# A change to a kernel

A Trainium2 kernel in raw Bass. Each change is traced through the code before it is run; then its result is given, and at the end why.

## The inputs

From the reference program:

~~~python
D_MODEL = 1024
BATCH = 1
SEQ = 1024
DEPTH = 1
DEC_BATCH = 1
DEC_SEQ = 32
PAST_LEN = 128
CHUNK = 64
D_POOL = 512
N_POOL_GROUPS = 4
POOL_GROUP = D_POOL // N_POOL_GROUPS
POOL_WINDOWS = (2, 4, 8, 16)
POOL_HIST = max(POOL_WINDOWS) - 1
D_CONV = 512
CONV_WIDTH = 31
CONV_HIST = CONV_WIDTH - 1
N_EXPERT_GROUPS = 4
EXPERTS_PER_GROUP = 8
TOP_K_INNER = 2
D_EXPERT = 256
IN_COLS = D_POOL + 2 * D_CONV + 2 * D_MODEL
RMS_EPS = 1e-6
LN_EPS = 1e-5
kernel_name = "gated_pool_conformer_hiermoe_stream"
_drawn_inputs = setup_inputs
def setup_inputs(seed: int = 0) -> dict:
    key = jax.random.key(seed)
    ks = jax.random.split(key, 24)
    n = lambda k, s, sc: jax.random.normal(k, s, jnp.float32) * sc
    G, E, F = N_EXPERT_GROUPS, EXPERTS_PER_GROUP, D_EXPERT
    return {
        'x_prompt': n(ks[0], (BATCH, SEQ, D_MODEL), 1.0),
        'x_sample': n(ks[1], (DEC_BATCH, DEC_SEQ, D_MODEL), 1.0),
        'state_pool': n(ks[2], (DEPTH, DEC_BATCH, POOL_HIST, D_POOL), 1.0),
        'state_conv': n(ks[3], (DEPTH, DEC_BATCH, CONV_HIST, D_CONV), 0.5),
        'g_mix': 1.0 + n(ks[4], (DEPTH, D_MODEL), 0.05),
        'w_in': n(ks[5], (DEPTH, D_MODEL, IN_COLS), D_MODEL ** -0.5),
        'w_pool_grp': n(ks[6], (DEPTH, N_POOL_GROUPS, POOL_GROUP, POOL_GROUP), POOL_GROUP ** -0.5),
        'pool_scale': 1.0 + n(ks[7], (DEPTH, D_POOL), 0.1),
        'w_pool_out': n(ks[8], (DEPTH, D_POOL, D_MODEL), D_POOL ** -0.5),
        'w_dw': n(ks[9], (DEPTH, CONV_WIDTH, D_CONV), CONV_WIDTH ** -0.5),
        'b_dw': n(ks[10], (DEPTH, D_CONV), 0.02),
        'ln_g': 1.0 + n(ks[11], (DEPTH, D_CONV), 0.05),
        'ln_b': n(ks[12], (DEPTH, D_CONV), 0.02),
        'w_conv_out': n(ks[13], (DEPTH, D_CONV, D_MODEL), D_CONV ** -0.5),
        'w_out': n(ks[14], (DEPTH, D_MODEL, D_MODEL), D_MODEL ** -0.5),
        'g_ffn': 1.0 + n(ks[15], (DEPTH, D_MODEL), 0.05),
        'w_rg': n(ks[16], (DEPTH, D_MODEL, G), D_MODEL ** -0.5),
        'b_rg': n(ks[17], (DEPTH, G), 0.01),
        'w_re': n(ks[18], (DEPTH, D_MODEL, G * E), D_MODEL ** -0.5),
        'b_re': n(ks[19], (DEPTH, G * E), 0.01),
        'w_gate': n(ks[20], (DEPTH, G, E, D_MODEL, F), D_MODEL ** -0.5),
        'w_up': n(ks[21], (DEPTH, G, E, D_MODEL, F), D_MODEL ** -0.5),
        'w_down': n(ks[22], (DEPTH, G, E, F, D_MODEL), F ** -0.5),
        'g_final': 1.0 + n(ks[23], (D_MODEL,), 0.05),
    }
def setup_inputs(seed=0):
    import zlib
    import numpy as np
    out = dict(_drawn_inputs(seed))
    spreads = {}
    factors = {'ln_b': 4.574, 'b_re': 3.455, 'b_rg': 5.94}
    for name, (base, spread) in spreads.items():
        noise = np.random.default_rng([zlib.crc32(name.encode()), seed]).standard_normal(out[name].shape)
        drawn = base * np.exp(spread * noise) if base else spread * noise
        out[name] = __import__('jax').numpy.asarray(drawn.astype(out[name].dtype))
    for name, factor in factors.items():
        out[name] = (out[name] * factor).astype(out[name].dtype)
    return out
~~~

## The kernel

This version passes the check below. Parts that the changes do not touch are left out, as marked.

~~~python
from contextlib import ExitStack
import concourse.bass as bass
from concourse import mybir
ACT = mybir.ActivationFunctionType
ALU = mybir.AluOpType
AX = mybir.AxisListType
F32 = mybir.dt.float32
F32R = mybir.dt.float32r
BF16 = mybir.dt.bfloat16
U32 = mybir.dt.uint32
I32 = mybir.dt.int32
P = 128
D = 1024
KD = D // P
# ... lines 15 to 38 left out
CAP = 104
# ... lines 40 to 42 left out
WHOLE = 1
PIECES = [slice(c, min(c + 2, KD)) for c in range(WHOLE, KD, 2)]
# ... lines 45 to 52 left out
def build(nc, I, O):
    with ExitStack() as ctx:
# ... lines 55 to 93 left out
        w_raw = [at(f"w_raw{s}", [P, KD, P], F32, a) for s, (a, b) in enumerate(W_AT)]
        w_lo = [at(f"w_lo{s}", [P, KD, P], F32R, a) for s, (a, b) in enumerate(W_AT)]
        w_hi = [at(f"w_hi{s}", [P, KD, P], F32R, b) for s, (a, b) in enumerate(W_AT)]
# ... lines 97 to 121 left out
        wo_raw = [[at(f"wo_raw{h}{q}", [P, 2, 512], F32, o) for q, o in enumerate(WO_AT[h])] for h in range(2)]
        wo_lo = [[at(f"wo_lo{h}{q}", [P, 2, 512], F32R, o) for q, o in enumerate(WO_AT[h])] for h in range(2)]
        wo_hi = [[at(f"wo_hi{h}{q}", [P, 2, 512], F32R, o + 4096) for q, o in enumerate(WO_AT[h])] for h in range(2)]
# ... lines 125 to 199 left out
        Y = [at(f"Y{u}", [P, D], F32, o) for u, o in enumerate((r_uv + 24576, r_uv + 28672, r_s + 4352, r_wo))]
        XT = at("XT", [P, WHOLE, P], F32, r_yp + 24576)
        XT_hi = at("XT_hi", [P, KD - WHOLE, P], F32R, r_yp + 24576 + WHOLE * P * 4)
        XT_lo = at("XT_lo", [P, KD - WHOLE, P], F32R, r_yp + 24576 + KD * P * 4)
        assert 24576 + (2 * KD - WHOLE) * P * 4 <= 32768
# ... lines 205 to 322 left out
        s_prep = sem("s_prep")
        s_tx = sem("s_tx")
        s_xtA = sem("s_xtA")
        s_xtD = sem("s_xtD")
        s_sg = sem("s_sg")
        s_act = sem("s_act")
        s_prod = sem("s_prod")
        s_athi = sem("s_athi")
        s_dnhi = sem("s_dnhi")
        s_dnlo = sem("s_dnlo")
        s_down = sem("s_down")
        s_yA = sem("s_yA")
        s_yD = sem("s_yD")
        s_gc = sem("s_gc")
        s_f1 = sem("s_f1")
        s_gfin = sem("s_gfin")
        s_fq = sem("s_fq")
        s_fs = sem("s_fs")
        s_fr = sem("s_fr")
        s_wd = sem("s_wd")
        s_ps = sem("s_ps")
        s_fa = sem("s_fa")
        s_fo = sem("s_fo")
        s_tri = sem("s_tri")
        s_ct = sem("s_ct")
        s_wl = [sem(f"s_wl{u}") for u in range(WB)]
        s_wn = [sem(f"s_wn{u}") for u in range(WB)]
        s_gh = sem("s_gh")
        s_gl = sem("s_gl")
        s_gp = sem("s_gp")
        s_tact = sem("s_tact")
        s_xg = [sem(f"s_xg{u}") for u in range(4)]
        s_ys = [sem(f"s_ys{u}") for u in range(WB)]
        s_yy = [sem(f"s_yy{t}") for t in range(TILES)]
        s_yf = sem("s_yf")
        w_in_v = I["w_in"][0].rearrange("(k p) m -> p k m", p=P)
        xp = I["x_prompt"][0]
        block = ctx.enter_context(nc.Block())
        def x_rows(t):
            return (xp[t * P:(t + 1) * P, :], P) if t < TILES - 1 else (I["x_sample"][0], LAST)
        def wait(eng, s, v):
            if not isinstance(v, int) or v > 0:
                eng.wait_ge(s, v)
        def groups(eng, step, p):
            for i in range(2):
                for u in range(WB):
                    step(p, i, u)
            with eng.Fori(2, GE // WB - 1) as i:
                for u in range(WB):
                    step(p, i, u)
            for u in range(WB):
                step(p, GE // WB - 1, u)
        def pass_count(eng):
            eng.wait_ge(s_np, 1)
            return eng.value_load(np_i[0:1, 0:1], min_val=1, max_val=PASSES)
        def rounds(eng, one, tail):
            n = one(0)
            with eng.If(n < 2):
                tail(1)
            with eng.If(n > 1):
                with eng.Fori(1, n) as p:
                    one(p)
# ... lines 385 to 390 stand in the diff
            return isinstance(i, int) and i == GE // WB - 1 and u >= WB - 2
        def runs(c, hist):
            a, b = c * CH, (c + 1) * CH
            out = []
            if a < SEQ:
                e = min(b, SEQ)
                out.append((0, hist + a, e - a))
            if b > SEQ:
                s = max(a, SEQ)
                out.append((s - a, 2 * hist + s, b - s))
            return out
        def turned(t, q, n):
            bank = (2 * t if t < 3 else 1 if t == 3 else 6) + q
            return ps[:, bank, :].rearrange("p (k t) -> p k t", k=4)[:, :, 0:n]
        GATE_P = D_POOL + 2 * D_CONV
        GATE_C = GATE_P + D
        PANELS = []
        for j in range(GR):
            PANELS += [("gb", j), ("ga", j), ("u", GR - 1 - j)]
        PANELS += [("gp", 0), ("gp", 1)]
        for j in range(KD - 2):
            PANELS += [("po", j), ("gp", j + 2)]
        PANELS += [("po", KD - 2), ("po", KD - 1)]
        PANELS += [("gc", j) for j in range(KD)] + [("co", j) for j in range(KD)]
        NPAN = len(PANELS)
        AT_PANEL = {p: m for m, p in enumerate(PANELS)}
        FIRST = 3
        def mm_count(m, c):
            return FIRST * c + m + 1 if m < FIRST else 3 * m + c + 1
        def depth(m):
            return GR if PANELS[m][0] in ("po", "co") else KD
        BY_ACT, BY_DVE = ("gb", "u", "gp", "gc"), ("ga", "po", "co")
        ev_A = [(0, 0), (2, 0), (0, 1), (2, 1), (0, 2), (2, 2)]
        ev_A += [(m, c) for m in range(FIRST, NPAN) if PANELS[m][0] in BY_ACT for c in range(CHUNKS)]
        ev_D = [(m, c) for m in range(NPAN) if PANELS[m][0] in BY_DVE for c in range(CHUNKS)]
        EV_A = {p: i + 1 for i, p in enumerate(ev_A)}
        EV_D = {p: i + 1 for i, p in enumerate(ev_D)}
        def wait_evicted(eng, m, c):
            if PANELS[m][0] in BY_ACT:
                eng.wait_ge(s_evA, EV_A[(m, c)])
            else:
                eng.wait_ge(s_evD, EV_D[(m, c)])
        def bank_of(m, c):
            return 3 * (m % 2) + c
        def slot_of(m):
            return m if m <= FIRST else (m - FIRST - 1) % 3
        def slot_before(m):
            return m - 4 if m < 7 else m - 3
        def load_count(m):
            return 1 if m <= FIRST else (m - FIRST - 1) // 3 + 2
        def panel_source(m):
            kind, j = PANELS[m]
            if kind == "po":
                return w_po_v[:, :, j * P:(j + 1) * P]
            if kind == "co":
                return w_co_v[:, :, j * P:(j + 1) * P]
            col = {"u": 0, "ga": D_POOL, "gb": D_POOL + D_CONV, "gp": GATE_P, "gc": GATE_C}[kind] + j * P
            return w_in_v[:, :, col:col + P]
        GRP = [(g, c) for g in reversed(range(GR)) for c in range(CHUNKS)]
        LAST_CO = NPAN - 1
        w_po_v = I["w_pool_out"][0].rearrange("(k p) m -> p k m", p=P)
        w_co_v = I["w_conv_out"][0].rearrange("(k p) m -> p k m", p=P)
# ... lines 453 to 464 left out
        LEFT, RIGHT = slice(0, 512), slice(512, 1024)
# ... lines 466 to 469 left out
        def split_chunks(rows=P):
            return ps[:, 0:2, :].rearrange("p b (c t) -> p (b c) t", c=4)[:, WHOLE:KD, 0:CAP]
# ... lines 472 to 477 left out
        def _(sp):
# ... lines 479 to 489 left out
            for t in range(TILES):
# ... lines 491 to 498 left out
                if t == 5:
                    for q, v in enumerate(("b_dw", "ln_g", "ln_b", "pool_scale")):
# ... lines 501 to 545 left out
            def load(e, it, u, which, wait_used=True):
                parts = ((gate_v, wgu[u][:, 0], s_gp, PAIRS), (up_v, wgu[u][:, 1], s_gp, PAIRS), (down_v, wdn[u][:], s_down, 1))
                for n, (src, dst, s_used, each) in enumerate(parts):
                    if n not in which:
                        continue
                    if wait_used:
                        wait(sp, s_used, (it - WB + 1) * each)
                    s1 = src[e] if isinstance(e, int) else src[bass.ds(e, 1)].rearrange("a p k f -> (a p) k f")
# ... lines 554 to 556 left out
            for n in range(2 * TILES):
# ... lines 558 to 561 left out
                if h == 1 and t >= 2:
                    h2_store(t - 2)
                    for u, part in EARLY_LOADS[t]:
                        sp.wait_ge(s_o, TILES + 3 * u)
                        load(u * E, 0, u, (part,), False)
# ... lines 567 to 572 left out
            for q, of in enumerate(("prompt", "sample")):
# ... lines 574 to 604 left out
            sp.wait_ge(s_tx, n_pass * (2 * GE))
# ... lines 606 to 612 left out
            for i, t in enumerate(TAIL[:-1]):
                store(i, t)
            for h, cols in enumerate((LEFT, RIGHT)):
# ... lines 616 to 620 left out
        def _(pool):
# ... lines 622 to 665 left out
            def x1_times_g(t, h):
                n = P if t < TILES - 1 else LAST
                pool.wait_ge(s_res, h * TILES + t + 1)
                cols = slice(h * 512, (h + 1) * 512)
# ... lines 670 to 726 left out
        def _(act):
            def h_hi_copy(t):
                n = P if t < TILES - 1 else LAST
                act.wait_ge(s_xT, t + 1)
                for q in range(2):
                    a = act.activation(h_hi[:, 4 * q:4 * q + 4, t * P:t * P + n], turned(t, q, n), ACT.Copy)
                a.then_inc(s_hhi, 1)
            def split_hi(m):
                s, K = slot_of(m), depth(m)
                act.wait_ge(s_w[s], 16 * load_count(m))
                act.activation(w_hi[s][:, 0:K], w_raw[s][:, 0:K], ACT.Copy).then_inc(s_whi, 1)
# ... lines 738 to 744 left out
            for t in range(TILES):
# ... lines 746 to 753 left out
                if t == 6:
                    act.wait_ge(s_ident, 2)
                    grow(V, 0, 0, 0, HIST, ACT.Copy)
                if t == 8:
                    grow(U, GR - 1, 2, 0, PH, ACT.Copy)
                    grow(V, 0, 0, 1, HIST, ACT.Copy)
# ... lines 760 to 770 left out
            act.activation(grp_hi[:], grp_raw[:], ACT.Copy).then_inc(s_grphi, 1)
            grow(U, GR - 1, 2, 1, PH, ACT.Copy)
            grow(V, 0, 0, 2, HIST, ACT.Sigmoid)
            grow(U, GR - 1, 2, 2, PH, ACT.Copy)
            def diff_hi(n):
                g = GR - 1 - n
                act.wait_ge(s_diff, n + 1)
                act.activation(d_hi[:, g, :], diff[:], ACT.Copy).then_inc(s_dhi, 1)
            def group_hi(i):
                g, c = GRP[i]
                act.wait_ge(s_grp, i + 1)
                act.activation(y_hi[:, g, c * CH:(c + 1) * CH], ps[:, 6 + i % 2, 0:CH], ACT.Copy,
# ... lines 783 to 786 left out
            def evict(m, c):
# ... lines 788 to 790 left out
                elif kind == "u":
                    grow(U, j, m, c, PH, ACT.Copy)
# ... lines 793 to 800 left out
            def ln_square(p):
                a, w = LN_PIECES[p]
                act.wait_ge(s_cen, p + 1)
                wait(act, s_qsum, p)
                act.activation(ln_sq[:, :, 0:w], C[:, :, a:a + w], ACT.Square).then_inc(s_csq, 1)
            def ln_root(p):
                w = LN_PIECES[p][1]
                act.wait_ge(s_var, p + 1)
                wait(act, s_norm, p)
# ... lines 810 to 819 left out
            def m_hi(j):
                act.wait_ge(s_madd, 3 * (j + 1))
                act.activation(m_parts[:, 0, j], by_tile(j, 0, TILES - 1), ACT.Copy)
                act.activation(m_parts_end[:, 0, j], M[:, j, FULL:T], ACT.Copy).then_inc(s_mhi, 1)
            def wo_split_hi(h, q):
                act.wait_ge(s_wo[h][q], 16)
                act.activation(wo_hi[h][q][:], wo_raw[h][q][:], ACT.Copy).then_inc(s_wohi, 1)
# ... lines 827 to 875 left out
            for c in range(CHUNKS):
                act.wait_ge(s_madd, 3 * (KD - 1) + c + 1)
                a, b = M_TILES[c]
                op = act.activation(m_parts[:, 0, KD - 1, a:b], by_tile(KD - 1, a, b), ACT.Copy)
                if c == CHUNKS - 1:
                    op = act.activation(m_parts_end[:, 0, KD - 1], M[:, KD - 1, FULL:T], ACT.Copy)
                op.then_inc(s_mhi, 1)
            for q in range(4):
                wo_split_hi(1, q)
            def h2_turned(t):
                n = P if t < TILES - 1 else LAST
                act.wait_ge(s_h2T, t + 1)
                wait(act, s_lg, t - 1)
                for q in range(2):
                    src = ps[:, 4 + q, :].rearrange("p (k t) -> p k t", k=4)[:, :, 0:n]
                    a = act.activation(h2T[:, t % 2, 4 * q:4 * q + 4, 0:n], src, ACT.Copy)
                a.then_inc(s_h2c, 1)
            def h2_scaled(t):
                n = P if t < TILES - 1 else LAST
                act.wait_ge(s_xg8, 2 * (t - TILES + 3))
                act.wait_ge(s_rs2, t + 1)
                act.activation(h2[0:n, t % 2, :], h2[0:n, t % 2, :], ACT.Copy, scale=rstd[0:n, t:t + 1]).then_inc(s_h2e, 1)
            def rows_low(q):
                lo, hi = BATCHES[q]
                for k in range(2):
                    act.wait_ge(s_ek, 2 * q + k + 1)
                    act.activation(slot_rows[:, k, lo:hi, 1], Ek[:, k, lo:hi], ACT.Copy, scale=row_lo[:]).then_inc(s_lo, 1)
            for t in range(TILES):
                n = P if t < TILES - 1 else LAST
                if t == TILES - 2:
                    rows_low(0)
                act.wait_ge(s_res, TILES + t + 1)
                wait(act, s_sq2, t)
                act.activation(squares2[0:n, :], x1[0:n, t, :], ACT.Square, accum_out=sumsq[0:n, t:t + 1]).then_inc(s_sq2, 1)
                act.wait_ge(s_sq2, t + 1)
                act.activation(rstd[0:n, t:t + 1], sumsq[0:n, t:t + 1], ACT.Sqrt, scale=1.0 / D,
                               bias=eps_rms[0:n, :]).then_inc(s_std2, 1)
                if t < TILES - 1:
                    h2_turned(t)
                if t == TILES - 2:
                    h2_scaled(t)
            h2_scaled(TILES - 1)
            def gate_hi(it, u, loads, j):
                act.wait_ge(s_wl[u], 32 * loads)
                wait(act, s_gp, (it - 1) * PAIRS + j + 1)
                act.activation(wgu_hi[j][:], wgu[u][:, :, PIECES[j], :], ACT.Copy).then_inc(s_gh, 1)
            act.wait_ge(s_h2st[1], 16 * (TILES // 2))
            act.wait_ge(s_lg, TILES)
            for j in range(PAIRS):
                act.wait_ge(s_wl[0], 32)
                act.activation(wgu_hi[j][:], wgu[0][:, :, PIECES[j], :], ACT.Copy).then_inc(s_gh, 1)
            rows_low(1)
            act.wait_ge(s_sT, 1)
            for q in range(2):
                op = act.activation(ends_out[:, q, :], ps[0:HIST + PH, 4 + 2 * q, :], ACT.Copy)
            op.then_inc(s_sC, 1)
            def exponentials():
                act.wait_ge(s_ra, 1)
                act.activation(dg[:], dg[:], ACT.Exp).then_inc(s_re, 1)
                act.wait_ge(s_ra, 2)
                act.activation(ex[:], ex[:], ACT.Exp).then_inc(s_re, 1)
                act.activation(sumsq[:, 0:1], eps_rms[:], ACT.Silu)
            def x_turned(it):
                act.wait_ge(s_tx, 2 * it + 1)
# ... lines 940 to 945 stand in the diff
                act.wait_ge(s_tact, it + 1)
                if out is AT_hi:
                    wait(act, s_down, it)
                act.activation(out[:, :, 0:CAP], act_turned(u), ACT.Copy).then_inc(s_athi, 1)
            n_pass = []
            def y_out(it, u, uses):
                act.wait_ge(s_down, it + 1)
                wait(act, s_ys[u], 16 * uses)
                if isinstance(it, int) and it == 0:
                    act.wait_ge(s_tail, 64)
                act.activation(Y[u][0:CAP, 0:512], ps[0:CAP, 4 + 2 * (u % 2), :], ACT.Copy).then_inc(s_yA, 1)
            def down_hi(p, i, u, halves):
                act.wait_ge(s_wn[u], 16 * (p * (GE // WB) + i + 1))
                for c in range(KF):
                    op = act.activation(halves[c][:], wdn[u][:, c, :], ACT.Copy)
                op.then_inc(s_dnhi, 1)
            def step(p, i, u):
                it = p * GE + i * WB + u
                b = u % 2
                if last(i, u):
                    act.wait_ge(s_tx, 2 * it + 2)
                    down_hi(p, i, u, end_hi)
                act.wait_ge(s_gp, (it + 1) * PAIRS)
                wait(act, s_prod, it)
                act.activation(sg[0:CAP, :], ps[0:CAP, 2 + b, 0:F], ACT.Silu).then_inc(s_sg, 1)
                if not last(i, u):
                    x_turned(it + 1)
                    for j in range(AHEAD, PAIRS):
                        gate_hi(it + 1, (u + 1) % WB, p * (GE // WB) + i + (u + 1) // WB + 1, j)
                if last(i, u):
                    at_hi(u, it, end_AT[0])
                if last(i, u) and isinstance(p, int):
                    n_pass.append(pass_count(act))
                if not (isinstance(i, int) and i == 0 and u == 0):
                    y_out(it - 1, (u - 1) % WB, p * (GE // WB) + i + (u - 1) // WB)
                if not last(i, u):
                    at_hi(u, it, AT_hi)
                if not last(i, u):
                    wait(act, s_down, it)
                    down_hi(p, i, u, wdn_hi)
                if not ending(i, u):
                    for j in range(AHEAD):
                        gate_hi(it + 2, (u + 2) % WB, p * (GE // WB) + i + (u + 2) // WB + 1, j)
            def one(p):
                if not isinstance(p, int):
                    for j in range(PAIRS):
                        gate_hi(p * GE, 0, p * (GE // WB) + 1, j)
                x_turned(p * GE)
                if isinstance(p, int):
                    exponentials()
                for j in range(AHEAD):
                    gate_hi(p * GE + 1, 1, p * (GE // WB) + 1, j)
                groups(act, step, p)
                y_out(p * GE + GE - 1, WB - 1, (p + 1) * (GE // WB) - 1)
                return n_pass[0]
            def tail(passes):
                for k in range(2):
                    for q, t in enumerate(SUMMED):
                        act.activation(w_diag[:, q, k, :], ident[:], ACT.Copy, scale=wts[:, t, k:k + 1]).then_inc(s_wd, 1)
                act.activation(end_diag[:], ident[:], ACT.Copy, scale=wts[:, END, 1:2]).then_inc(s_wd, 1)
                act.activation(sumsq[:, 0:1], eps_rms[:], ACT.Sqrt)
                for i, t in enumerate(TAIL[:-1]):
                    n = P if t < TILES - 1 else LAST
# ... lines 1009 to 1012 left out
                    wait(act, s_fq, i - 1)
# ... lines 1014 to 1025 left out
        def _(dve):
            def h_lo_split(t):
                n = P if t < TILES - 1 else LAST
                dve.wait_ge(s_hhi, t + 1)
                for q in range(2):
                    d = dve.tensor_tensor(h_lo[:, 4 * q:4 * q + 4, t * P:t * P + n], turned(t, q, n),
                                          h_hi[:, 4 * q:4 * q + 4, t * P:t * P + n].bitcast(F32), ALU.subtract)
                d.then_inc(s_hlo, 1)
            def split_lo(m):
                s, K = slot_of(m), depth(m)
                dve.wait_ge(s_whi, m + 1)
                dve.tensor_tensor(w_lo[s][:, 0:K], w_raw[s][:, 0:K], w_hi[s][:, 0:K].bitcast(F32),
                                  ALU.subtract).then_inc(s_wlo, 1)
# ... lines 1039 to 1058 left out
            dve.tensor_tensor(grp_lo[:], grp_raw[:], grp_hi[:].bitcast(F32), ALU.subtract).then_inc(s_grplo, 1)
# ... lines 1060 to 1107 left out
            def pool_group(m):
# ... lines 1109 to 1118 left out
                dve.scalar_tensor_tensor(out=diff[:, w - 1:SEQ], in0=src[:, PH + w - 1:PH + SEQ], scalar=1.0 / w,
                                         in1=U[:, g, PH + w - 1:PH + SEQ], op0=ALU.mult, op1=ALU.subtract)
                dve.wait_ge(s_pool, pooled[0])
                dve.tensor_tensor(diff[:, 0:w - 1], diff[:, 0:w - 1], U[:, g, PH:PH + w - 1], ALU.subtract)
                dve.scalar_tensor_tensor(out=diff[:, SEQ:T], in0=src[:, UW - DEC:UW], scalar=1.0 / w,
                                         in1=U[:, g, UW - DEC:UW], op0=ALU.mult, op1=ALU.subtract).then_inc(s_diff, 1)
            def diff_lo(n):
# ... lines 1126 to 1128 left out
                dve.tensor_tensor(d_lo[:, g, :], diff[:], d_hi[:, g, :].bitcast(F32), ALU.subtract).then_inc(s_dlo, 1)
            def group_lo(i):
                g, c = GRP[i]
                dve.wait_ge(s_yhi, i + 1)
                dve.scalar_tensor_tensor(out=y_lo[:, g, c * CH:(c + 1) * CH], in0=ps[:, 6 + i % 2, 0:CH],
                                         scalar=vecs[:, SCALE + g:SCALE + g + 1],
                                         in1=y_hi[:, g, c * CH:(c + 1) * CH].bitcast(F32),
                                         op0=ALU.mult, op1=ALU.subtract).then_inc(s_ylo, 1)
# ... lines 1137 to 1156 left out
            def m_lo(j):
                dve.wait_ge(s_mhi, j + 1)
                dve.tensor_tensor(m_parts[:, 1, j], by_tile(j, 0, TILES - 1), m_parts[:, 0, j].bitcast(F32), ALU.subtract)
                dve.tensor_tensor(m_parts_end[:, 1, j], M[:, j, FULL:T], m_parts_end[:, 0, j].bitcast(F32),
                                  ALU.subtract).then_inc(s_mlo, 1)
            def wo_split_lo(h, q):
                dve.wait_ge(s_wohi, 4 * h + q + 1)
                dve.tensor_tensor(wo_lo[h][q][:], wo_raw[h][q][:], wo_hi[h][q][:].bitcast(F32), ALU.subtract).then_inc(s_wolo, 1)
# ... lines 1165 to 1172 left out
            def ln_mean_sum(p):
# ... lines 1174 to 1177 left out
                wait(dve, s_mean, p)
                ln_add(C[:, :, a:a + w], 0, w, s_csum)
            def ln_square_sum(p):
                w = LN_PIECES[p][1]
                dve.wait_ge(s_csq, p + 1)
                wait(dve, s_var, p)
                ln_add(ln_sq[:, :, 0:w], 1, w, s_qsum)
            def ln_centre(p):
                a, w = LN_PIECES[p]
                dve.wait_ge(s_mean, p + 1)
                dve.tensor_tensor(C[:, :, a:a + w], C[:, :, a:a + w], wide(ps[:, 6, 0:w], w), ALU.subtract).then_inc(s_cen, 1)
# ... lines 1189 to 1194 left out
            def swish_split(p):
# ... lines 1196 to 1200 left out
                dve.tensor_tensor(a_lo[:, :, a:e], C[:, :, a:e], a_hi[:, :, a:e].bitcast(F32), ALU.subtract).then_inc(s_alo, 1)
# ... lines 1202 to 1286 left out
            for c in range(CHUNKS):
                dve.wait_ge(s_mhi, KD + c)
                a, b = M_TILES[c]
                op = dve.tensor_tensor(m_parts[:, 1, KD - 1, a:b], by_tile(KD - 1, a, b),
                                       m_parts[:, 0, KD - 1, a:b].bitcast(F32), ALU.subtract)
                if c == CHUNKS - 1:
                    op = dve.tensor_tensor(m_parts_end[:, 1, KD - 1], M[:, KD - 1, FULL:T],
                                           m_parts_end[:, 0, KD - 1].bitcast(F32), ALU.subtract)
# ... lines 1295 to 1299 left out
            def h2_tile(t):
                dve.wait_ge(s_rs2, t + 1)
                wait(dve, s_h2st[t % 2], 16 * (t // 2))
# ... lines 1303 to 1320 left out
            def choose(q):
# ... lines 1322 to 1333 left out
                chain(dve.tensor_tensor(tgb, tgb, b3(gm[:, 0:nb], G), ALU.subtract))
# ... lines 1335 to 1366 left out
                h, t = divmod(n, TILES)
                rows = P if t < TILES - 1 else LAST
                dve.wait_ge(s_o, n + 1)
                dve.wait_ge(s_xr[n % 2], 16 * (n // 2 + 1))
                x1_half = x1[0:rows, t, h * 512:(h + 1) * 512]
                if t < TILES - 1:
                    dve.tensor_tensor(x1_half, xr[0:rows, n % 2, :], ps[0:rows, n % 4, :], ALU.add).then_inc(s_res, 1)
                else:
                    chain(dve.tensor_tensor(x1_half, xr[0:rows, n % 2, :], ps[0:rows, n % 4, :], ALU.add))
                    dve.tensor_tensor(x1_half, x1_half, ps[LAST:2 * LAST, n % 4, :], ALU.add).then_inc(s_res, 1)
                if n < 4:
                    wo_split_lo(1, n)
                if n == 6:
                    dve.wait_ge(s_rc, 16 * 6)
                    dve.tensor_tensor(w_r[:], w_r[:], g_col[:].unsqueeze(2).to_broadcast((P, KD, NR)), ALU.mult).then_inc(s_wr, 1)
                    dve.memset(L[:, TILES - 1, :], 0.0)
                if h == 1:
                    if t >= 1:
                        logit_row(t - 1)
                    if t == EARLY:
                        dve.wait_ge(s_tri, 1)
                        choose(0)
                    if t == EARLY + 1:
                        place_ranks(0)
                    if t < TILES - 1:
                        root2(t)
                    if t == EARLY + 1:
                        place_slots(0)
                    if t < TILES - 2:
                        h2_tile(t)
            dve.wait_ge(s_h2T, TILES)
            dve.wait_ge(s_lg, TILES - 2)
            for q in range(2):
                src = ps[:, 4 + q, :].rearrange("p (k t) -> p k t", k=4)[:, :, 0:LAST]
                d = dve.tensor_copy(h2T[:, (TILES - 1) % 2, 4 * q:4 * q + 4, 0:LAST], src)
            d.then_inc(s_h2c, 1)
            root2(TILES - 1)
            logit_row(TILES - 1)
            choose(1)
            place_ranks(1)
            place_slots(1)
            def passes_and_weights():
                dve.tensor_tensor(dg[:], L[:, :, 0:G], b3(gmax[:], G), ALU.subtract).then_inc(s_ra, 1)
                dve.tensor_tensor(swap[:], at_best[:, :, 0], at_best[:, :, 1], ALU.is_gt)
                dve.tensor_tensor(ex[:], best[:, :, 1], best[:, :, 0], ALU.subtract).then_inc(s_ra, 1)
                dve.wait_ge(s_cnt, 1)
                chain(dve.tensor_reduce(nmax[:], ps[:, 5, 0:GE], AX.X, ALU.max))
                chain(dve.tensor_tensor(ge8[:], nmax[:].to_broadcast((P, PASSES - 1)), thr[:], ALU.is_gt))
                chain(dve.tensor_reduce(np_f[:], ge8[:], AX.X, ALU.add))
                dve.tensor_scalar(np_i[:, 1:2], np_f[:], 0.0, None, ALU.add)
                dve.tensor_scalar(np_i[:, 0:1], np_f[:], 1.0, None, ALU.add).then_inc(s_np, 1)
                dve.wait_ge(s_re, 2)
                chain(dve.tensor_reduce(zsum[:], dg[:], AX.X, ALU.add))
                chain(dve.tensor_scalar(den[:], ex[:], 1.0, None, ALU.add))
                chain(dve.tensor_tensor(den[:], den[:], zsum[:], ALU.mult))
                dve.scalar_tensor_tensor(out=share[:, :, 0], in0=swap[:], scalar=0.5, in1=ex[:], op0=ALU.is_lt, op1=ALU.max)
                dve.tensor_tensor(share[:, :, 1], swap[:], ex[:], ALU.max)
                chain(dve.reciprocal(den[:], den[:]))
                chain(dve.tensor_tensor(wts[:], share[:], den[:].unsqueeze(2).to_broadcast((P, TILES, 2)), ALU.mult))
            def gate_lo(it, u, j):
                dve.wait_ge(s_gh, it * PAIRS + j + 1)
# ... lines 1428 to 1434 stand in the diff
                return ap[0:CAP, e:e + 1] if isinstance(e, int) else ap[0:CAP, bass.ds(e, 1)]
            def g_column(e, u):
                dve.tensor_copy(g_now[0:CAP, u:u + 1], column(g_idx, e)).then_inc(s_gc, 1)
            n_pass = []
            def y_out(it, u, uses, e):
                dve.wait_ge(s_down, it + 1)
                wait(dve, s_ys[u], 16 * uses)
                if isinstance(it, int) and it == 0:
                    dve.wait_ge(s_tail, 64)
                dve.tensor_copy(s_now[0:CAP, u:u + 1], column(s_idx, e))
                dve.tensor_copy(Y[u][0:CAP, 512:1024], ps[0:CAP, 5 + 2 * (u % 2), :]).then_inc(s_yD, 1)
            def at_lo(u, it, parts):
                dve.wait_ge(s_athi, it + 1)
                dve.tensor_tensor(parts[1][:, :, 0:CAP], act_turned(u), parts[0][:, :, 0:CAP].bitcast(F32),
                                  ALU.subtract).then_inc(s_act, 1)
            def down_lo(it, u, halves):
                dve.wait_ge(s_dnhi, it + 1)
                for c in range(KF):
                    op = dve.tensor_tensor(wdn_lo[u][:, c, :], wdn[u][:, c, :], halves[c][:].bitcast(F32), ALU.subtract)
                op.then_inc(s_dnlo, 1)
            def step(p, i, u):
                it = p * GE + i * WB + u
                b = u % 2
                if not (isinstance(i, int) and i == GE // WB - 1):
                    g_column(u * E + i + 1, u)
                if last(i, u):
                    down_lo(it, u, end_hi)
                dve.wait_ge(s_sg, it + 1)
                wait(dve, s_tact, it)
                dve.tensor_tensor(act_out[0:CAP, :], sg[0:CAP, :], ps[0:CAP, 2 + b, F:2 * F], ALU.mult).then_inc(s_prod, 1)
                nu = (u + 1) % WB
                if not last(i, u):
                    x_turned(it + 1)
                    for j in range(AHEAD, PAIRS):
                        gate_lo(it + 1, nu, j)
                if last(i, u):
                    dve.wait_ge(s_tx, 2 * it)
                    at_lo(u, it, end_AT)
                if last(i, u) and isinstance(p, int):
                    n_pass.append(pass_count(dve))
                if not (isinstance(i, int) and i == 0 and u == 0):
                    y_out(it - 1, (u - 1) % WB, p * (GE // WB) + i + (u - 1) // WB, (u - 1) * E + i if u > 0 else (WB - 1) * E + i - 1)
                if not last(i, u):
                    at_lo(u, it, (AT_hi, AT_lo))
                if not last(i, u):
                    down_lo(it, u, wdn_hi)
                if not ending(i, u):
                    for j in range(AHEAD):
                        gate_lo(it + 2, (u + 2) % WB, j)
            def one(p):
                step_no = [0]
                def prep(op):
                    step_no[0] += 1
                    op.then_inc(s_prep, 1)
                    dve.wait_ge(s_prep, p * PREP + step_no[0])
                if not isinstance(p, int):
                    for k in range(2):
                        placed(k, 0, TILES).then_inc(s_where, 1)
                dve.wait_ge(s_rows, p + 1)
                slots = ps[0:CAP, FIND_BANK if isinstance(p, int) else FIND_AGAIN, 0:4 * GE]
                parts = slots.rearrange("p (h e) -> p e h", h=4)
                by_group = parts.rearrange("p (g e) h -> p g e h", g=G)
                offset = 0.0 if isinstance(p, int) else TOP
                if isinstance(p, int):
# ... lines 1499 to 1502 left out
                if not isinstance(p, int):
# ... lines 1504 to 1509 left out
                if isinstance(p, int):
# ... lines 1511 to 1514 left out
                if isinstance(p, int):
# ... lines 1516 to 1527 left out
            def add_first(t):
                dve.wait_ge(s_yf, 16 * TILES)
                add_expert(t, 0, slice(0, D), s_f1)
            def add_second(t):
                dve.wait_ge(s_yy[t], 16)
                dve.wait_ge(s_f1, FIRST_ADDS.index(t) + 1)
                add_expert(t, 1, LEFT if t == END else slice(0, D), s_fa)
# ... lines 1535 to 1568 left out
        def _(pe):
            def product(m, c, hi, lo):
                s, K = slot_of(m), depth(m)
                for k in range(K):
                    for q, (a, r) in enumerate(((w_hi, hi), (w_hi, lo), (w_lo, hi))):
# ... lines 1574 to 1622 left out
            def grouped(i):
# ... lines 1624 to 1631 left out
                for q, (a, r) in enumerate(((grp_hi, d_hi), (grp_hi, d_lo), (grp_lo, d_hi))):
                    op = pe.matmul(ps[:, 6 + i % 2, 0:CH], a[:, g, :], r[:, g, c * CH:(c + 1) * CH], start=(q == 0), stop=(q == 2))
                op.then_inc(s_grp, 1)
            def mean(p):
                w = LN_PIECES[p][1]
                pe.wait_ge(s_csum, p + 1)
                wait(pe, s_cen, p)
                pe.matmul(ps[:, 6, 0:w], ln_mean[:], ln_total[:, 0, 0:w], start=True, stop=True).then_inc(s_mean, 1)
            def variance(p):
                w = LN_PIECES[p][1]
                pe.wait_ge(s_qsum, p + 1)
                wait(pe, s_lstd, p)
# ... lines 1644 to 1667 left out
            def h2_turn(t):
                n = P if t < TILES - 1 else LAST
                pe.wait_ge(s_res, TILES + t + 1)
                wait(pe, s_h2c, t)
# ... lines 1672 to 1675 left out
            def logits(t):
# ... lines 1677 to 1680 left out
                wait(pe, s_lrow, t)
# ... lines 1682 to 1712 left out
                return m
            def out_part(n, ks):
                h, t = divmod(n, TILES)
                for k in ks:
                    if h == 0 and (n < 2 or k == KD - 1):
                        pe.wait_ge(s_mlo, k + 1 if k < KD - 1 else m_ready(t))
                    if t == 0:
                        pe.wait_ge(s_wolo, 4 * h + k // 2 + 1)
                    if t < TILES - 1:
                        o = 2 * KD * P * t + k * P
                        hi, lo = hT[:, o:o + P], hT[:, o + KD * P:o + KD * P + P]
                        terms = ((hi, wo_hi), (lo, wo_hi), (hi, wo_lo))
                    else:
                        o = 2 * KD * FULL + k * 2 * LAST
                        both = hT[:, o:o + P]
                        terms = ((both, wo_hi), (both, wo_lo))
                    for q, (a, w) in enumerate(terms):
                        op = pe.matmul(ps[:, n % 4, :], a, w[h][k // 2][:, k % 2, :], start=(k == 0 and q == 0),
                                       stop=(k == KD - 1 and q == len(terms) - 1))
                if ks[-1] == KD - 1:
                    op.then_inc(s_o, 1)
            for n in range(2):
                wait_evicted(pe, LAST_CO - 1, n)
                out_part(n, range(KD - 1))
            for n in range(2 * TILES):
                h, t = divmod(n, TILES)
                if n < 2:
                    out_part(n, (KD - 1,))
                else:
                    if n == 2:
                        wait_evicted(pe, LAST_CO - 1, 2)
                    elif n == 3:
                        wait_evicted(pe, LAST_CO, 0)
                    else:
                        pe.wait_ge(s_res, n - 3)
                    out_part(n, range(3))
                    if h == 1 and t >= 1:
                        h2_turn(t - 1)
                    out_part(n, range(3, KD - 1))
                    if h == 1 and 1 <= t < TILES - 1:
                        logits(t - 1)
                    if (h, t) == (1, EARLY + 1):
                        ranks(0)
                    out_part(n, (KD - 1,))
            logits(TILES - 2)
            h2_turn(TILES - 1)
            ranks_before()
            logits(TILES - 1)
            find(0)
            pe.wait_ge(s_lrow, TILES)
            pe.wait_ge(s_sC, 1)
            for q in range(2):
                for g in range(GR):
                    m = pe.transpose(ps[0:HIST + PH, 4 + 2 * q, g * P:(g + 1) * P], ends[:, q, g, :], ident[:])
            m.then_inc(s_sT, 1)
            keep_running(0, 1)
            ranks(1)
            keep_running(0, 3)
            find(1).then_inc(s_rows, 1)
            for t in range(TILES):
                m = pe.matmul(ps[:, 5, 0:GE], one_b[:], A[:, t, :], start=(t == 0), stop=(t == TILES - 1))
# ... lines 1774 to 1781 stand in the diff
                    if c % 4 == 3:
                        m.then_inc(s_tx, 1)
            def act_turn(it, u):
                pe.wait_ge(s_prod, it + 1)
                turned_in = act_out[0:CAP, :].rearrange("r (p c) -> r c p", c=KF)
                for c in range(KF):
                    m = pe.transpose(ps[:, 2 + u % 2, c * P:c * P + CAP], turned_in[:, c, :], ident[0:CAP, 0:CAP])
                m.then_inc(s_tact, 1)
            def down(it, u, halves, turned, columns=(0, 1)):
                A_hi, A_lo = turned
                b = u % 2
                pe.wait_ge(s_act, it + 1)
                wait(pe, s_yA, it - 1)
                wait(pe, s_yD, it - 1)
                pe.wait_ge(s_dnlo, it + 1)
                for h in columns:
                    cols = slice(h * 512, (h + 1) * 512)
                    for c in range(KF):
                        for q, (a, w) in enumerate(((A_hi, halves[c][:, cols]), (A_lo, halves[c][:, cols]),
                                                    (A_hi, wdn_lo[u][:, c, cols]))):
                            m = pe.matmul(ps[0:CAP, 4 + 2 * b + h, :], a[:, c, 0:CAP], w, start=(c + q == 0),
                                          stop=(c == KF - 1 and q == 2))
                if columns[-1] == 1:
                    m.then_inc(s_down, 1)
            def step(p, i, u):
                it = p * GE + i * WB + u
                b = u % 2
# ... lines 1809 to 1821 stand in the diff
                                                    (XT_hi, wgu_lo[u][:, :, c, :]))):
                            m = pe.matmul(both, a[:, c - WHOLE, 0:CAP], w, start=(c + q == 0), stop=(c == KD - 1 and q == 2))
                    m.then_inc(s_gp, 1)
                if not last(i, u):
                    x_turn(it + 1, (u + 1) % WB, p * (GE // WB) + i + (u + 1) // WB)
                if last(i, u):
                    down(it - 1, u - 1, wdn_hi, (AT_hi, AT_lo), (0,))
                    act_turn(it, u)
                    down(it - 1, u - 1, wdn_hi, (AT_hi, AT_lo), (1,))
                else:
                    if not (isinstance(i, int) and i == 0 and u == 0):
                        down(it - 1, (u - 1) % WB, wdn_hi, (AT_hi, AT_lo))
                    act_turn(it, u)
            def one(p):
                if isinstance(p, int):
                    keep_running(0, 14)
                else:
                    wait(pe, s_yA, p * GE)
                    for k in range(2):
                        pe.wait_ge(s_where, 2 * p + 2 + k + 1)
                        for t in range(TILES):
                            m = pe.matmul(ps[0:CAP, FIND_AGAIN, 2 * k * GE:2 * (k + 1) * GE], where[:, k, t, :],
                                          slot_rows[:, k, t].rearrange("p h e -> p (h e)"),
                                          start=(t == 0), stop=(t == TILES - 1))
                    m.then_inc(s_rows, 1)
                x_turn(p * GE, 0, p * (GE // WB))
                groups(pe, step, p)
                n = pass_count(pe) if isinstance(p, int) else None
                down(p * GE + GE - 1, WB - 1, end_hi, end_AT)
                return n
            def residual(t):
                for h in range(2):
                    pe.matmul(ps[:, t + h, :], ident[:], x1[:, t, h * 512:(h + 1) * 512], start=True, stop=False)
            def expert_rows(t, k):
                q = SUMMED.index(t)
                if k == 0:
                    pe.wait_ge(s_yf, 16 * TILES)
                else:
                    pe.wait_ge(s_yy[t], 16)
                pe.wait_ge(s_wd, k * len(SUMMED) + q + 1)
                for h in range(2):
                    m = pe.matmul(ps[:, t + h, :], w_diag[:, q, k, :], yy[k][t][:, h * 512:(h + 1) * 512],
                                  start=False, stop=(k == 1))
                return m
            def tail(passes):
                residual(0)
                residual(2)
                pe.wait_ge(s_yA, passes * GE)
                pe.wait_ge(s_yD, passes * GE)
                residual(4)
                residual(6)
                for t in SUMMED:
                    expert_rows(t, 0)
                for t in SUMMED:
                    expert_rows(t, 1).then_inc(s_ps, 1)
                pe.wait_ge(s_fo, TAIL.index(0) + 1)
                pe.wait_ge(s_f1, FIRST_ADDS.index(END) + 1)
                pe.matmul(ps[:, 1, :], ident[:], x1[:, END, RIGHT], start=True, stop=False)
                pe.wait_ge(s_yy[END], 16)
                pe.wait_ge(s_wd, 2 * len(SUMMED) + 1)
                pe.matmul(ps[:, 1, :], end_diag[:], yy[1][END][:, RIGHT], start=False, stop=True).then_inc(s_ps, 1)
# ... lines 1883 to 1904 left out
~~~

## The check

Each version is built for the chip and then run in the instruction-level simulator with its race detector on. The run must end, and the outputs must be finite and agree with the reference within bounds. A version can fail by a data race, a semaphore race, a deadlock, NaN or inf, wrong values, a read of memory that it has not written, or a refusal by the build. The simulator fills memory that was never written with NaN and refuses most reads of bytes that still belong to an earlier tile. The race detector takes semaphore waits and drains, with what follows from them, as order. Queue order serves between TensorE's matmuls and transposes, except in the row-tile case below; on another engine it does not order a compute instruction's write after an earlier compute instruction's read, whatever the distance. It also counts as data races, when nothing orders them, two engines on one PSUM bank and 32-partition quadrant, reads included; two matmuls from different row tiles of one tiling mode into one bank and quadrant; and two Pool instructions in which different Q7 cores both read or both write the same 16 partitions, the cores being counted from each operand's start partition. A wait on an engine's compute instruction covers its earlier compute instructions. Most reads of SBUF or PSUM bytes last written under another tensor's name are refused, padding included.

## Change 1, to the kernel above

~~~diff
--- before.py
+++ after.py
@@ -385,6 +385,8 @@
                 tail(n)
         def nothing():
             pass
+        def first(it):
+            return isinstance(it, int) and it == 0
         def last(i, u):
             return isinstance(i, int) and i == GE // WB - 1 and u == WB - 1
         def ending(i, u):
@@ -940,6 +942,11 @@
                 wait(act, s_gp, it * PAIRS)
                 act.activation(XT[:, :, 0:CAP], ps[:, 0, :].rearrange("p (c t) -> p c t", c=4)[:, 0:WHOLE, 0:CAP],
                                ACT.Copy).then_inc(s_xtA, 1)
+                if first(it):
+                    act.activation(XT_hi[:, 0:4 - WHOLE, 0:CAP], split_chunks()[:, 0:4 - WHOLE], ACT.Copy).then_inc(s_xtA, 1)
+                    act.wait_ge(s_tx, 2 * it + 2)
+                    act.activation(XT_hi[:, 4 - WHOLE:, 0:CAP], split_chunks()[:, 4 - WHOLE:], ACT.Copy).then_inc(s_xtA, 1)
+                    return
                 act.wait_ge(s_tx, 2 * it + 2)
                 act.activation(XT_hi[:, :, 0:CAP], split_chunks(), ACT.Copy).then_inc(s_xtA, 1)
             def at_hi(u, it, out):
@@ -1428,7 +1435,13 @@
                 dve.tensor_tensor(wgu_lo[u][:, :, PIECES[j], :], wgu[u][:, :, PIECES[j], :], wgu_hi[j][:].bitcast(F32),
                                   ALU.subtract).then_inc(s_gl, 1)
             def x_turned(it):
-                dve.wait_ge(s_xtA, 2 * it + 2)
+                if first(it):
+                    for n, part in enumerate((slice(0, 4 - WHOLE), slice(4 - WHOLE, KD - WHOLE))):
+                        dve.wait_ge(s_xtA, n + 2)
+                        dve.tensor_tensor(XT_lo[:, part, 0:CAP], split_chunks()[:, part], XT_hi[:, part, 0:CAP].bitcast(F32),
+                                          ALU.subtract).then_inc(s_xtD, 1)
+                    return
+                dve.wait_ge(s_xtA, 2 * it + 3)
                 wait(dve, s_gp, it * PAIRS)
                 dve.tensor_tensor(XT_lo[:, :, 0:CAP], split_chunks(), XT_hi[:, :, 0:CAP].bitcast(F32), ALU.subtract).then_inc(s_xtD, 1)
             def column(ap, e):
@@ -1774,8 +1787,9 @@
             m.then_inc(s_cnt, 1)
             def x_turn(it, u, quarter):
                 pe.wait_ge(s_xg[u], 16 * (quarter + 1))
-                wait(pe, s_xtA, 2 * it)
-                wait(pe, s_xtD, it)
+                if not first(it):
+                    pe.wait_ge(s_xtA, 2 * it + 1)
+                    pe.wait_ge(s_xtD, it + 1)
                 for c in range(KD):
                     r = P if c == 0 else CAP
                     m = pe.transpose(ps[:, c // 4, (c % 4) * P:(c % 4) * P + r], X[0:r, u, c * P:(c + 1) * P], ident[0:r, 0:r])
@@ -1809,13 +1823,15 @@
                 both = ps[0:CAP, 2 + b, :].rearrange("p (h f) -> p h f", h=2)
                 if isinstance(i, int) and i == 0 and u == 0:
                     pe.wait_ge(s_prep, (p + 1) * PREP)
-                pe.wait_ge(s_xtA, 2 * it + 1)
+                pe.wait_ge(s_xtA, 1 if first(it) else 2 * it + 2)
                 wait(pe, s_act, it - 1)
                 pe.wait_ge(s_wl[u], 32 * (p * (GE // WB) + i + 1))
                 for c in range(WHOLE):
                     pe.matmul(both, XT[:, c, 0:CAP], wgu[u][:, :, c, :], start=(c == 0), stop=False)
-                pe.wait_ge(s_xtD, it + 1)
+                pe.wait_ge(s_xtD, 1 if first(it) else it + 2)
                 for j in range(PAIRS):
+                    if first(it) and j == 1:
+                        pe.wait_ge(s_xtD, 2)
                     pe.wait_ge(s_gl, it * PAIRS + j + 1)
                     for k, c in enumerate(range(PIECES[j].start, PIECES[j].stop)):
                         for q, (a, w) in enumerate(((XT_hi, wgu_hi[j][:, :, k, :]), (XT_lo, wgu_hi[j][:, :, k, :]),
~~~

### Trace

1. The hunks in order.
 - Helper hunk: adds `first(it)`, true only for the Python integer 0.
 - ACT `x_turned`: for trip 0 the single copy into XT_hi becomes two copies. The first covers indices 0:3 and the second covers 3:7. Each increments s_xtA, and the s_tx wait for 2 moves between them.
 - DVE `x_turned`: for trip 0 there are two subtractions into XT_lo, waiting for s_xtA 2 and 3, each incrementing s_xtD. Later trips wait for `2 * it + 3`.
 - PE `x_turn`: trip 0 has no wait on s_xtA or s_xtD, and later trips wait for s_xtA `2 * it + 1` and s_xtD `it + 1`.
 - PE `step`: the s_xtA wait becomes 1 or `2 * it + 2`. The s_xtD wait becomes 1 or `it + 2`, with an extra wait for 2 at j == 1 of trip 0.
 - Memory involved: PSUM banks 0 and 1, and SBUF XT, XT_hi and XT_lo.

2. Where does `first` hold? `it = p * GE + i * WB + u` is the integer 0 only for p = 0, i = 0, u = 0. Here `GE // WB` is the number of groups, with `WB` slots in each. `rounds` calls `one(0)`, then `one(p)` with a register p, and `groups` uses integers for i = 0 and 1. ACT calls `x_turned(p * GE)`, PE calls `x_turn(p * GE, ...)` and `step(0, 0, 0)`, so all three see 0. DVE's own call for trip 0 sits in the omitted lines of its `one`. The printed `step` only calls `x_turned(it + 1)`. With p = 0 the matching call gives 0 under any form like ACT's. A later pass gets a register and so takes the general branch on every engine.

3. The s_xtA ledger.
 - Trip 0: XT copy gives 1, XT_hi[0:3] gives 2, XT_hi[3:7] gives 3.
 - Trip 1: XT gives 4, XT_hi gives 5.
 - General trip it ≥ 1: XT gives 2it+2, XT_hi gives 2it+3.
 - PE's XT wait is 1 for trip 0 and 4 for trip 1, which are exact.
 - DVE's wait for trip 1 is 2+3 = 5, exact.
 - PE's `x_turn(1)` waits for 3, the last ACT read of trip 0. A middle trip, 17, waits for 35 = 2·16+3.
 - At the start of a second pass, it = GE, the wait is 2GE+1, and trip GE−1 ended on 2(GE−1)+3 = 2GE+1. It agrees.

4. The s_xtD ledger. Trip 0 gives 1 and 2, trip 1 gives 3, and trip it gives it+2. PE's `x_turn(1)` waits for 2 and `x_turn(17)` for 18 = 16+2. `step` for trip 1 waits for 3. At it = GE, `x_turn` waits for GE+1, which trip GE−1 supplied. No wait exceeds what has been posted, and none is short by one.

5. Which chunks fall into each half? `split_chunks` gives chunks 1 to 7 of banks 0 and 1, four chunks to a bank. `[:, 0:4 - WHOLE]` is indices 0, 1, 2, thus chunks 1, 2, 3 in bank 0. `[:, 4 - WHOLE:]` is indices 3 to 6, thus chunks 4 to 7 in bank 1. XT_hi has KD − WHOLE = 7 entries, so `[:, 3:]` has 4, equal to the source. DVE's second part is slice(3, 7), again 4. Shapes match on every operand.

6. Is each half transposed before it is read? PE increments s_tx after c = 3 and after c = 7. ACT has `act.wait_ge(s_tx, 2 * it + 1)`, value 1, before the first half, which covers chunks 0 to 3. The second half follows `act.wait_ge(s_tx, 2 * it + 2)`, value 2. While ACT reads chunks 1 to 3 from bank 0, PE may still be writing bank 1, a different bank. PE has no later write in bank 0 until `x_turn(1)`.

7. Can ACT and DVE meet in one bank? DVE's first subtraction reads bank 0 after s_xtA ≥ 2, when both ACT reads of bank 0 have completed. ACT may at that time read bank 1. DVE's second subtraction reads bank 1 only after s_xtA ≥ 3, when ACT's read of bank 1 is complete. The next ACT read of bank 0 is in trip 1, behind s_tx ≥ 3, and that transposition stands behind `pe.wait_ge(s_xtD, it + 1)` = 2. So DVE is out of both banks as well. The suspected collision does not occur.

8. Does PE read halves that are not ready? The pieces are 1:3, 3:5, 5:7 and 7:8. At j = 0, c is 1 and 2, XT indices 0 and 1, both inside the first half. s_xtD ≥ 1 says DVE has written XT_lo[0:3], and DVE itself had waited for s_xtA ≥ 2, so XT_hi[0:3] is also there. At j = 1, c is 3 and 4, indices 2 and 3. Index 3 belongs to the second half, and `if first(it) and j == 1: pe.wait_ge(s_xtD, 2)` precedes it. j = 2 and 3 follow in PE's program. Concurrent writes to indices 3 to 6 are on bytes disjoint from the j = 0 reads of 0 and 1.

9. Is XT_hi now written too early over an older tenant of those bytes? The first half moves from behind s_tx ≥ 2 to behind s_tx ≥ 1. In `x_turn` nothing is waited for between c = 3 and c = 7, so the second count brings no knowledge of other engines. XT itself, beside it in r_yp, was already written behind count 1. PE's earlier matmuls precede the transposes, so the completion count of c = 3 covers them. For XT_lo the wait is still on an ACT instruction writing XT_hi. The omitted layout lines cannot alter this, because the same predecessors are known at both counts.

10. Overwrites across trips. XT_hi of trip 1 is written behind `wait(act, s_gp, it * PAIRS)`, count PAIRS, which PE posts after all of trip 0's pieces, one per j. XT_lo of trip 1 stands behind the same count on DVE. The early `return` in trip 0 skips only zero-count waits.

11. Could the stricter waits close a cycle? ACT in trip 0 waits only for s_tx 1 and 2, and PE posts both without a wait on ACT or DVE in `x_turn(0)`, apart from the gathered rows. ACT therefore reaches 3 unaided, and DVE reaches 2 on that. PE's extra wait for 2 then passes. The following `exponentials()` on ACT comes after these posts, so its wait on DVE's s_ra cannot hold them back. PE's `x_turn(1)` stands after all trip 0 gate matmuls, with 3 and 2 already due.

12. Operand rules and semaphores. Each subtraction has one PSUM input and one SBUF input on VectorE, and the outputs are in SBUF. Only ACT increments s_xtA and only DVE increments s_xtD. The Trainium skill's ScalarE and VectorE queues are strict FIFO, and the check lets a wait on a compute instruction cover the engine's earlier compute instructions, so a threshold has one meaning. Omitted lines might hold another wait on these two semaphores. No printed line shows one.

13. Weighing up. No fault was met. The riskiest new access is PE's read of XT_hi and XT_lo index 3 at j = 1 of trip 0, closed by the added `pe.wait_ge(s_xtD, 2)`. Next is DVE reading bank 0 while ACT has moved to bank 1, closed by `dve.wait_ge(s_xtA, n + 2)`. The arithmetic is unchanged, so the values should match as before. The forecast is a pass, with the residual risk in unseen users of the shifted counts.

Verdict before the run: it passes the check (chance of passing: 92 in 100).

### Result

The version passed the check. It also gave the right result on a Trainium2 chip.

## Why change 1 passed

A near version deadlocked:

~~~text
DeadlockException: Deadlock detected!
simulate(): machine quiescent with 6 timeline(s) still parked — deadlock:
  Core 0: ACT waits for PE, PE waits for DVE, DVE waits for ACT.
  The program has branches, so an instruction said to be still to come may never run.
  Core 0: ACT is stuck at I-1655 (Activation, kernel.py:923): s_gp (Sem235) is 4 and must be >= 5. PE I-9433 (Matmult, kernel.py:1838) would add 1, but comes 6 instructions after I-9427, where PE is stuck; 123 more instructions would add to it.
[cut]
~~~

From that version to this one:

~~~diff
--- before.py
+++ after.py
@@ -949,4 +949,5 @@
                     return
                 act.wait_ge(s_tx, 2 * it + 2)
+                act.activation(XT_hi[:, :, 0:CAP], split_chunks(), ACT.Copy).then_inc(s_xtA, 1)
             def at_hi(u, it, out):
                 act.wait_ge(s_tact, it + 1)
~~~

The change shifts two running counts by one extra post in trip 0, so every later wait depends on each later trip posting exactly twice to s_xtA. Trip 0 posts three times. For trip 1 the XT copy gives 4, and `act.activation(XT_hi[:, :, 0:CAP], split_chunks(), ACT.Copy).then_inc(s_xtA, 1)` gives 5, which `dve.wait_ge(s_xtA, 2 * it + 3)` needs.

The near version lacks that line after the trip-0 `return`. Its s_xtA would stop at 4, so DVE never subtracts for trip 1, and s_xtD stays at 2 where PE's trip 1 needs `it + 2` = 3. The message fits. s_gp is 4, all of trip 0's pieces. ACT needs 5, which is `(it - 1) * PAIRS + j + 1` for it = 2, j = 0 in `gate_hi`. PE's I-9433 comes 6 instructions after the stuck I-9427: likely the six matmuls of trip 1's first piece, two chunks by three terms. The message does not name the DVE and PE semaphores. The rule, from the code, is that no threshold may exceed the posts that can be made before it passes, and none may fall short of the post it relies on.

Inside trip 0, `pe.wait_ge(s_xtD, 2)` at j == 1 guards index 3 of XT_hi and XT_lo. Its removal was not run.

The trace in hindsight. The forecast was right. Step 3 decided it: "Trip 1: XT gives 4, XT_hi gives 5" counts the very post that the near version lacks, and step 4 carries it on to s_xtD.

Step 10 is false in "skips only zero-count waits". At it = 0 the DVE `return` also skips `dve.wait_ge(s_xtA, 2 * it + 3)`, a wait for 3, and the ACT one skips the general s_tx wait for 2. Both are repeated inside the trip-0 branches, so nothing is lost.

Step 2 rested on DVE's unprinted call for trip 0, and step 12 left open other users of the two semaphores. The pass settles the first for the simulator, and for the second it shows no fault on the paths that ran.

To carry over. When one trip of a pipelined loop splits a copy and posts an extra increment, recount posts per trip in both the special and the general branch against every shifted threshold on all engines. Check also that the general branch still contains its own copy and post after the early return.
